# A change to a kernel

A Trainium2 kernel in raw Bass. Each change is traced through the code before it is run; then its result is given, and at the end why.

## The inputs

From the reference program:

~~~python
D_MODEL = 1024
BATCH = 1
SEQ = 512
DEPTH = 2
GRID_W = 64
CTX_LEN = 256
MLA_HEADS = 8
MLA_NOPE = 64
MLA_ROPE = 32
MLA_V = 64
MLA_QK = MLA_NOPE + MLA_ROPE
MLA_WIDTH = MLA_HEADS * MLA_V
Q_RANK = 256
KV_RANK = 128
SC_WIDTH = 256
SC_K = 3
CF_WIDTH = 256
CF_K = 31
D_MIX = MLA_WIDTH + SC_WIDTH + CF_WIDTH
IN_SPLITS = (Q_RANK, KV_RANK, MLA_ROPE, MLA_WIDTH, SC_WIDTH, SC_WIDTH, SC_WIDTH, SC_WIDTH, 2 * CF_WIDTH, CF_WIDTH)
D_IN = Q_RANK + KV_RANK + MLA_ROPE + MLA_WIDTH + 4 * SC_WIDTH + 3 * CF_WIDTH
ROPE_THETA = 10000.0
Q_BLOCK = 128
EPS = 1e-6
LN_EPS = 1e-5
DEPTH_2 = 1
HEAD_DIM = 64
N_HEADS_DIL = 8
N_HEADS_FOX = 8
D_DIL = N_HEADS_DIL * HEAD_DIM
D_FOX = N_HEADS_FOX * HEAD_DIM
D_MIX_2 = D_DIL + D_FOX
D_IN_2 = 3 * D_DIL + 3 * D_FOX + N_HEADS_FOX
DILATED_BRANCHES = ((128, 1), (512, 4), (2048, 16))
SEG = 128
BLOCK_Q = 128
N_BUCKETS = 32
MAX_DISTANCE = 2048
N_GROUPS = 4
EXPERTS_PER_GROUP = 8
N_EXPERTS = N_GROUPS * EXPERTS_PER_GROUP
D_EXPERT = 256
def setup_inputs(seed=0):
    out = dict(first_inputs(seed))
    for name, value in second_inputs(seed + 1).items():
        if name != "x":
            out[name + "_2"] = value
    return out
def setup_inputs(seed=0):
    import zlib
    import numpy as np
    out = dict(_drawn_inputs(seed))
    spreads = {}
    factors = {'q_norm_w': 8.0,
     'kv_norm_w': 5.466,
     'q_head_norm_w': 8.0,
     'k_head_norm_w': 8.0,
     'cf_conv_b': 3.1,
     'cf_ln_w': 4.962,
     'cf_ln_b': 4.354,
     'cf_pw_b': 3.43,
     'out_norm_dil_2': 4.054,
     'out_norm_fox_2': 3.52,
     'ffn_norm_2': 3.076,
     'b_router_group_2': 8.0,
     'b_router_expert_2': 8.0,
     'final_norm_2': 2.739}
    for name, (base, spread) in spreads.items():
        noise = np.random.default_rng([zlib.crc32(name.encode()), seed]).standard_normal(out[name].shape)
        drawn = base * np.exp(spread * noise) if base else spread * noise
        out[name] = __import__('jax').numpy.asarray(drawn.astype(out[name].dtype))
    for name, factor in factors.items():
        out[name] = (out[name] * factor).astype(out[name].dtype)
    return out
~~~

## The kernel

This version passes the check below. Parts that the changes do not touch are left out, as marked.

~~~python
from contextlib import ExitStack
import numpy as np
import concourse.bass as bass
from concourse import mybir
F32 = mybir.dt.float32
F32R = mybir.dt.float32r
I32 = mybir.dt.int32
U32 = mybir.dt.uint32
ACT = mybir.ActivationFunctionType
ALU = mybir.AluOpType
AX = mybir.AxisListType
NX = 512
NC = 256
NT = NX + NC
D = 1024
KT = 8
# ... lines 17 to 30 left out
    at = 0
# ... lines 32 to 38 left out
class Queue:
    def __init__(self, sem):
        self.sem, self.count, self.ops = sem, 0, []
    def __call__(self, make, *after, signal=True):
        self.ops.append((_tokens(after), make, (self.sem, 1) if signal else None))
# ... lines 44 to 46 left out
        return (self.sem, self.count)
    def dma(self, out, src, slot, *after):
        slot.count += 16
        self.ops.append((_tokens(after), lambda e: e.dma_start(out, src), (slot.sem, 16)))
        return (slot.sem, slot.count)
    def last(self):
        return (self.sem, self.count)
# ... lines 54 to 56 left out
    def run(self, e, ops, seen):
        for op in ops:
# ... lines 59 to 63 left out
            if op[0] == "guard":
# ... lines 65 to 67 left out
                with e.Else():
                    for sem, before, by in raised:
                        e.wait_ge(sem, before)
                        e.sem_inc(sem, by)
                continue
            after, make, signal = op
            for sem, value in after:
                if seen.get(sem.num, 0) < value:
                    e.wait_ge(sem, value)
                    seen[sem.num] = value
# ... lines 78 to 80 left out
class Slot:
    def __init__(self, sem):
        self.sem, self.count = sem, 0
    def token(self):
        self.count += 16
        return (self.sem, self.count)
class Buf:
    def __init__(self, ap, slot=None):
        self.ap, self.free, self.slot, self.was = ap, [], slot, None
# ... lines 90 to 92 left out
    def take(self):
        b = self.bufs.pop(0)
        assert b.free is not None, "taken before its last readers are known"
        b.was, b.free = b.free, None
        self.bufs.append(b)
        return b
# ... lines 99 to 104 left out
def _tokens(after):
    out = []
    for a in after:
        if a is None:
            continue
        if isinstance(a, tuple) and len(a) == 2 and isinstance(a[1], int):
            out.append(a)
        else:
            out += _tokens(a)
    return out
def plan(items, base, end):
    rng = np.random.default_rng(0)
    order = sorted(items, key=lambda x: (-(x[3] - x[2]), -x[1]))
# ... lines 118 to 137 left out
def setup(nc, ctx, dram):
    K = Ctx()
    K.nc, K.d = nc, dram
    sem = lambda name: ctx.enter_context(nc.semaphore(name))
    K.pe, K.act, K.dve, K.pool, K.sp = (Queue(sem(n)) for n in ("s_pe", "s_act", "s_dve", "s_pool", "s_sp"))
    K.slot = lambda name: Slot(sem(name))
    kb = 1024
    row = NT * 4
    items = [
# ... lines 147 to 156 left out
    for l, a in ((0, 0), (1, 50)):
# ... lines 158 to 160 left out
        items += [
# ... lines 162 to 165 left out
            (f"wuq{l}", 6 * kb, a + 10, end), (f"wukv{l}", 4 * kb, a + 10, end), (f"pw{l}", 2 * kb, a + 10, a + 24),
# ... lines 167 to 169 left out
            (f"ga{l}", 4 * r, a + 24, a + 30), (f"gc{l}", 2 * r, a + 24, a + 24),
            (f"qT{l}", 4 * r, a + 30, a + 30), (f"kT{l}", 4 * row, a + 30, a + 30),
            (f"P{l}", 4 * row, a + 30, a + 30), (f"PTa{l}", 12 * kb, a + 30, a + 30), (f"PTb{l}", 6 * kb, a + 30, a + 30),
            (f"PTc{l}", 4 * kb if l == 0 else 32, a + 30, a + 30), (f"og{l}", 3 * kb, a + 30, a + 30),
            (f"wo{l}", 48 * kb, a + 40, a + 42),
# ... lines 175 to 181 stand in the diff
        ("tmpf", 4 * 2 * kb, 110, 130), ("fC", 2 * kb, 110, 120), ("self", 4 * kb, 110, 110), ("sel", 4 * kb, 110, 120),
        ("vdil", 8 * kb, 100, 113), ("vfox", 8 * kb, 100, 120), ("q2", 8 * kb, 110, 120), ("k2", 8 * kb, 110, 120),
        ("tab", 3 * 2 * kb, 110, 113), ("lnn", 2 * kb, 110, 113), ("tri", 2 * kb, 110, 120),
# ... lines 185 to 191 stand in the diff
    ] + [(f"gu{i}", 16 * kb, 114 if i < 1 else 130 if i < 3 else 131 if i < 5 else 140, 199) for i in range(N_GU)] \
      + [(f"dn{i}", 8 * kb, 130 if i < 3 else 131 if i < 5 else 140, 199) for i in range(N_DN)]
    base = 16512
    K.at = plan(items, base, 229344)
    def sb(name, shape, dt=F32, where=None, skip=0):
        return nc.alloc_sbuf_tensor_at(name, shape, dt, offset=K.at[where or name] + skip)
    K.sb = sb
    return K
class Weights:
    def __init__(self, K, srcs):
        self.K, self.srcs, self.done = K, srcs, []
        self.raw = [Buf(K.sb(f"raw{i}", [128, 1024], F32, "raw", 4096 * i), K.slot(f"s_raw{i}")) for i in range(2)]
        self.hi = [Buf(K.sb(f"whi{i}", [128, 1024], F32R, "whi", 4096 * i)) for i in range(2)]
        self.lo = [Buf(K.sb(f"wlo{i}", [128, 1024], F32R, "wlo", 4096 * i)) for i in range(2)]
# ... lines 206 to 213 left out
    def split(self):
        K, i = self.K, len(self.done)
        if i >= len(self.srcs):
            return
        raw, hi, lo = self.raw[i % 2], *self.place.get(i, (self.hi[i % 2], self.lo[i % 2]))
        assert hi.free is not None and lo.free is not None
        t_hi = K.act(lambda e: e.activation(hi.ap[:, :], raw.ap[:, :], ACT.Copy), self.loaded[i], hi.free)
        t_lo = (K.dve if i in self.on_dve else K.pool)(lambda e: e.tensor_tensor(lo.ap[:, :], raw.ap[:, :], hi.ap[:, :].bitcast(F32), ALU.subtract),
                                                       self.loaded[i], t_hi, lo.free)
        raw.free = [t_hi, t_lo]
        hi.free = lo.free = None
        self.done.append((hi, lo, t_hi, t_lo))
        self.load()
# ... lines 227 to 231 left out
        hi, lo, _, _ = self.done[i]
        hi.free = lo.free = [tok]
# ... lines 234 to 236 left out
    def add(self, steps, rate, wait=0):
# ... lines 238 to 254 left out
        self.hi, self.lo, self.t_hi, self.t_lo = hi, lo, t_hi, t_lo
def mm3(K, dst, ws, xs, gap=None, order=None):
    tok = None
    order = order or list(range(len(ws)))
# ... lines 259 to 271 left out
    hi, lo, t_hi, t_lo = w
    return [Pair(hi.ap[:, 128 * k:128 * k + m], lo.ap[:, 128 * k:128 * k + m], t_hi, t_lo) for k in range(KT)]
def begin(K):
    nc, d = K.nc, K.d
    pe, act, dve, pool, sp = K.pe, K.act, K.dve, K.pool, K.sp
    sb = K.sb
    K.ident = sb("ident", [128, 128])
    K.ones = sb("ones", [128, 128])
    K.ctab = sb("ctab", [128, 4, 32])
    K.stab = sb("stab", [128, 4, 32])
    K.small = sb("small", [128, SMALL["n"]])
    K.c2T = sb("c2T", [128, KT, 32])
    K.nhalf = sb("nhalf", [128, 16])
    K.mod = sb("mod", [128, 2, 4, KT, 2])
    K.rope_w = sb("rope_w", [128, 4, 32])
    K.rope_t = sb("rope_t", [128, 4, 4, 32])
    K.stat = sb("stat", [128, 256])
    K.modrow = sb("modrow", [128, 512])
    K.t_small = sp.dma(K.small[:, :], d["small"], K.slot("s_small"))
    K.t_ident = act.dma(K.ident[:, :], d["ident"], K.slot("s_ident"))
    K.t_ones = dve(lambda e: e.memset(K.ones[:, :], 1.0))
    K.t_nhalf = dve(lambda e: e.memset(K.nhalf[:, :], -0.5))
    t = dve(lambda e: e.memset(K.c2T[:, :, :], 0.0))
    K.t_c2 = act(lambda e: e.activation(K.c2T[:, :, 0:2],
                                        K.small[:, SMALL["c"]:SMALL["c"] + 16].rearrange("p (k v) -> p k v", v=2),
                                        ACT.Silu), K.t_small, t)
    K.psum = K.ctx.enter_context(nc.psum_tensor("ps", [128, 4096], F32))
    ps = [Buf(K.psum[:, 1024 * i:1024 * i + 1024]) for i in range(4)]
    K.ps, K.px = Ring(ps[:2]), Ring(ps[2:])
    K.s_rope = K.slot("s_rope")
    K.t_mod_read = []
    K.beside = Beside()
def fence(K):
    return [q.last() for q in (K.pe, K.act, K.dve, K.pool)]
def small(K, name, l, n, i=0, cols=1):
    at = SMALL[name] + n * l + i
# ... lines 308 to 332 left out
    tok = K.pe(lambda e: e.transpose(s.ap[:, 512:640], K.modrow[:, 0:128], K.ident[:, :]), t_row, K.t_ident)
# ... lines 334 to 340 left out
    s.free = [t, t_shift]
    return [tok], [t_scale, t_shift]
def quarter_h(K, q, x, t_x, r, t_r, t_mod, tmps, hx, hT):
    rest = []
    for k in (2 * q, 2 * q + 1):
        b = tmps.take()
        b.free = []
        for v, (c, n) in enumerate(((0, NX), (NX, NC))):
            scale, shift = K.mod[:, 0, 1, k, v:v + 1], K.mod[:, 0, 0, k, v:v + 1]
# ... lines 350 to 354 left out
    for v, b, o, hi, lo, shift, t_hi in rest:
        t_lo = K.dve(lambda e, o=o, hi=hi, lo=lo, shift=shift: e.scalar_tensor_tensor(lo, o, shift, hi.bitcast(F32), ALU.add, ALU.subtract), t_hi)
        hT[v].append(Pair(hi, lo, t_hi, t_lo))
        b.free = b.free + [t_lo]
# ... lines 359 to 381 left out
    K.mod_jobs = wg, jobs, load
# ... lines 383 to 387 left out
        for at, (l, part, q) in enumerate(jobs):
# ... lines 389 to 414 left out
        K.t_mod[1] = [t_done[1, 0], t_done[1, 1]]
        K.t_gate = [t_done[0, 2], t_done[1, 2]]
    return steps()
class Norm:
    def __init__(self, K, nt, d=D, eps=EPS, nk=KT, ring=None, c=0):
        self.K, self.nt, self.d, self.eps, self.nk, self.k, self.c = K, nt, d, eps, nk, 0, c
        self.ring = ring or K.px
        self.s = self.ring.hold()
    def add(self, sq, tok):
        K, k = self.K, self.k
# ... lines 425 to 431 left out
        K, n = self.K, self.nt
        t = K.dve(lambda e: e.tensor_scalar(ms, self.s.ap[:, 0:n], 1.0 / self.d, self.eps, ALU.mult, ALU.add), self.tok, *after)
        self.s.free = [t]
        self.ring.release(self.s)
        return K.pool(lambda e: e.tensor_tensor(rstd, ms, K.nhalf[:, 0:n], ALU.pow), t, K.t_nhalf)
def across(K, rstd, t_rstd, nt, diag, t_diag_free, c=0):
# ... lines 438 to 441 left out
        tok = K.pe(lambda e, g=g, i=i: e.matmul(s.ap[:, 128 * i:128 * i + 128], K.ones[:, :], g.ap, start=True, stop=True),
                   t, s.was if i == 0 else None)
        g.free = [tok]
# ... lines 445 to 448 left out
    db.free = [t]
# ... lines 450 to 468 left out
        hi, lo = hh[:, k, c:c + n], hl[:, k, c:c + n]
# ... lines 470 to 489 left out
def tmp_ring(K, name, n, width=816):
    return Ring([Buf(K.sb(f"{name}_{i}", [128, width], F32, name, 4 * width * i)) for i in range(n)])
def first_layer_block(K, l, hT, wt, w0, tmps, head=(), after=None):
    pe, act, dve, pool, sp, d, px = K.pe, K.act, K.dve, K.pool, K.sp, K.d, K.px
    both = l == 0
# ... lines 495 to 498 left out
    sb = lambda name, shape, dt=F32: K.sb(name + str(l), shape, dt)
# ... lines 500 to 504 left out
    after = after or fence(K)
# ... lines 506 to 512 left out
        K.t_tab = [sp.dma(K.ctab[:, :, :], d["ctab"], K.slot("s_ctab")), sp.dma(K.stab[:, :, :], d["stab"], K.slot("s_stab"))]
# ... lines 514 to 527 left out
        ws = pairs or tile_pairs(wt.get(i), m)
        ws2 = [Pair(p.hi, p.lo, [p.t_hi, s.was], p.t_lo) for p in ws[:1]] + ws[1:]
        tok = mm3(K, dst, ws2, hT, beside.gap)
# ... lines 531 to 539 left out
        t2 = act(lambda e: e.activation(b.ap[:, 0:nn], s.ap[:, 0:nn], ACT.Square), tok, b.was)
        s.free = [t2]
# ... lines 542 to 571 left out
        s.free = b.free = [t]
# ... lines 573 to 594 left out
        buf.free = [t_hi, t_lo]
# ... lines 596 to 634 left out
        s.free = [t_g[j]]
    t_q, t_k, t_v = [None] * 6, [None] * 6, [None] * 6
    def rope(x, i, q):
# ... lines 638 to 644 left out
        def go(t):
            b = tmps.take()
            o = b.ap[:, 0:32 * h].rearrange("p (h c) -> p h c", c=32)
            for a in range(2):
                t1 = pool(lambda e, a=a: e.tensor_tensor(o[:, :, 16 * a:16 * a + 16], x[:, :, 16 - 16 * a:32 - 16 * a],
                                                         sn[:, 16 * a:16 * a + 16].unsqueeze(1).to_broadcast([128, h, 16]), ALU.mult), t, st.t_rope, b.was)
            t2 = pool(lambda e: e.tensor_tensor(x, x, cs, ALU.mult), t1)
            t3 = pool(lambda e: e.tensor_tensor(x, x, o, ALU.add), t2)
# ... lines 653 to 655 left out
    def qkv():
# ... lines 657 to 667 left out
        for i in range(6):
# ... lines 669 to 714 left out
            t2 = dve(lambda e, i=i, ff=ff: e.tensor_tensor(kN[:, i, :, 0:64], kN[:, i, :, 0:64], ff[:, 8:16].unsqueeze(2).to_broadcast([128, 8, 64]), ALU.mult), t, t_kc)
            if has_q:
                t = dve(lambda e, i=i, ff=ff: e.tensor_tensor(qN[:, i, :, :], qN[:, i, :, :], ff[:, 0:8].unsqueeze(2).to_broadcast([128, 8, QK]), ALU.mult), t1, t_qc)
            t3 = rope(krN[:, i:i + 1, :], i, False)(t_kr2[i])
# ... lines 719 to 726 left out
        K.free_rope = [pool.last()]
    def layer_norm():
# ... lines 729 to 737 left out
        for k in range(2):
            b = tmps.hold()
            for c, n, o in zc:
                t = dve(lambda e, s=s, k=k, c=c, n=n, o=o: e.scalar_tensor_tensor(
                    z[:, k, o:o + n], s.ap[:, c:c + n], -1.0 / 256, z[:, k, o:o + n], ALU.mult, ALU.add), tok)
                t2 = act(lambda e, b=b, k=k, c=c, n=n, o=o: e.activation(b.ap[:, c:c + n], z[:, k, o:o + n], ACT.Square), t, b.was)
            sq.append((b, t2))
        s.free = [t]
        (b0, ta), (b1, tb) = sq
        t2 = pool(lambda e: e.tensor_tensor(b1.ap[:, 0:nn], b1.ap[:, 0:nn], b0.ap[:, 0:nn], ALU.add), ta, tb)
        b0.free = [t2]
# ... lines 749 to 752 left out
        b1.free = [nz.add(b1.ap, t2)]
# ... lines 754 to 759 left out
        for k in range(2):
            for c, n, o in zc:
                t = dve(lambda e, k=k, c=c, n=n, o=o: e.tensor_tensor(z[:, k, o:o + n], z[:, k, o:o + n], rb.ap[:, c:c + n], ALU.mult), t_rb)
                t_zs[k] = act(lambda e, k=k, n=n, o=o: e.activation(z[:, k, o:o + n], z[:, k, o:o + n], ACT.Silu,
                                                                   scale=small(K, "ln_w", l, 2, k), bias=small(K, "ln_b", l, 2, k)), t)
        rb.free = [t]
# ... lines 766 to 782 left out
    for at, (name, i) in enumerate(TILES):
        if at == TILES.index(("sc_in", 0)):
            beside.drain(st.mod) if both else None
# ... lines 786 to 795 left out
        s, tok = product(w0 + at, cols=all_segs if name == "ckv" else segs)
# ... lines 797 to 829 left out
    K.free_stat = fence(K)
    attention(K, l, st.qN, st.kN, st.vN, t_q, t_k, t_v, ga, t_g, yp)
    return yp
def attention(K, l, qN, kN, vN, t_q, t_k, t_v, ga, t_g, yp):
    pe, act, dve, pool = K.pe, K.act, K.dve, K.pool
    both = l == 0
    n_own = NT if both else NX
    sm = float(np.float32(QK) ** np.float32(-0.5))
    after = [pe.last(), act.last(), dve.last(), pool.last()]
    ring = lambda name, n, shape: Ring([Buf(K.sb(f"{name}{l}_{i}", [128, *shape], F32, f"{name}{l}", 4 * int(np.prod(shape)) * i)) for i in range(n)])
# ... lines 840 to 842 left out
    PTc = ring("PTc", 2, (2, 256)) if both else None
    for r in (P, PT0, PT1, gate) + ((PTc,) if both else ()):
        for b in r.bufs:
            b.free = after
    ps = K.psum
    S2 = [Buf(ps[:, o:o + NT]) for o in (0, 1024)]
    G = Ring([Buf(ps[:, 512 * i:512 * i + 512]) for i in range(4, 8)])
    for b in S2 + G.bufs:
# ... lines 851 to 856 stand in the diff
    units = [(h, i) for h in range(HEADS) for i in range(per)]
    heads, Pn, PTs = {}, {}, {}
    rests = []
    def finish_turns():
        while rests:
# ... lines 862 to 884 left out
    def scores(u):
# ... lines 886 to 903 left out
        P_ = P.take()
# ... lines 905 to 907 left out
        for j in range(n):
            t1 = act(lambda e, j=j: e.activation(P_.ap[:, w * j:w * j + w], s.ap[:, w * j:w * j + w], ACT.Exp, bias=stat[:, c0 + j:c0 + j + 1],
                                                 accum_out=stat[:, c0 + 2 + j:c0 + 3 + j]), t, P_.was)
        s.free = [t1]
# ... lines 912 to 941 left out
        P_.free = [tok]
# ... lines 943 to 960 left out
        s.free = [t]
        yh, yl = ya[i // 4]
        hi, lo = (y[:, p, c % NX:c % NX + n] for y in (yh, yl))
        t_hi = act(lambda e: e.activation(hi, b.ap[:, 0:n], ACT.Copy), t, after)
# ... lines 965 to 998 left out
def out_pass(K, l, seg, c, n, wt, w0, yp, src, dst, acc, tmps, after, last, side=None):
    pe, act, dve, pool = K.pe, K.act, K.dve, K.pool
    out = []
    for f in range(KT):
        s = K.ps.take()
        ws = tile_pairs(wt.get(w0 + f))
# ... lines 1005 to 1010 left out
        x, t_x, done = src(f)
# ... lines 1012 to 1031 left out
def first_block(K):
    pe, act, dve, pool, sp, d, sb = K.pe, K.act, K.dve, K.pool, K.sp, K.d, K.sb
# ... lines 1034 to 1037 left out
    for i in range(4):
        t_xc += 2 * [sp.dma(xc[:, 2 * i:2 * i + 2, :], d["xc"][:, 2 * i:2 * i + 2, :], K.slot(f"s_xc{i}"))]
    wq = [sb(f"wmod0_{i}", [128, KT, 512], F32, *(("wgate2", 16384 * i - 16384) if i else ("wmod0", 0))) for i in range(3)]
    load = lambda q, *after: sp.dma(wq[q % 3][:, :, :], d["w_mod0"][q], K.slot(f"s_mod{q}"), *after)
    t_wq = [load(0)]
    w_in, w_out = [], []
    srcs = []
    for l in range(2):
        w_in.append(len(srcs))
        srcs += [d["w_in"][l, i] for i in range(len(TILES))]
        w_out.append(len(srcs))
# ... lines 1049 to 1054 stand in the diff
    srcs += [d["w_out2"][k] for k in range(KT)]
    wt = K.wt = Weights(K, srcs)
    wt.on_dve = tuple(range(58,69))+(83,85,87)
    for b in wt.hi + wt.lo:
        b.free = []
    for i in (2, 3):
        wt.place[i] = tuple(Buf(sb(f"wx{i}{p}", [128, 1024], F32R, "wx", 4096 * (2 * i - 4 + j))) for j, p in enumerate("hl"))
# ... lines 1062 to 1085 left out
    rows = quarter_mod(K, wq[0], t_wq[0], [])
# ... lines 1087 to 1096 left out
    for q in range(4):
# ... lines 1098 to 1101 left out
        if q < 3:
            rows = quarter_mod(K, wq[(q + 1) % 3], t_wq[q + 1], K.t_mod_read)
            if q < 2:
                for j in (2 * q + 2, 2 * q + 3):
                    K.mod_jobs[0][j].free = [rows[1]]
                    K.mod_jobs[2](j)
        toks.append(quarter_product(K, q, places[1], tile_pairs(wt.done[1]), hT))
        if q < 3:
            K.t_mod_read, t_mod = quarter_columns(K, q + 1, rows[0], rows[2])
            t_h = quarter_h(K, q + 1, xc, t_xc, rb.ap, t_rb, t_mod, tmps, hx, hT)
        toks.append(quarter_product(K, q, places[2], tile_pairs(wt.done[2]), hT))
    K.t_mod = [None, None]
    for i in range(HEAD):
        wt.release(i, toks[i])
# ... lines 1116 to 1122 stand in the diff
    tmps = K.tmps = tmp_ring(K, "tmpc", 5)
    for b in xr.bufs + tmps.bufs:
        b.free = after
    def source(c, n):
        ahead = []
        def load(f):
            if f < KT:
                b = xr.take()
                ahead.append((b, act.dma(b.ap[:, 0:n], d["xc"][:, f, c:c + n], b.slot, b.was)))
# ... lines 1132 to 1145 left out
    hx = [[sb(f"h{c}{p}1", [128, KT, n], F32R) for p in "hl"] for c, n in (("x", NX), ("c", NC))]
    steps = next_h(K, acc, t_acc, 4, 0, NX, lambda k: x1[:, k, :], t_x1, 0, hx[0], 1, tmps, 0, after, hT[0])
    acc_c = sb("accc", [128, NC])
    t_xc1, t_acc = out_pass(K, 0, 1, 0, NC, wt, w_out[0], yp, source(NX, NC), lambda f: xc1[:, f, :], acc_c[:, :], tmps, after, True,
                            lambda f: [next(steps, None) for _ in range((0, 1, 1, 1, 2, 2, 2, 2)[f])])
    for _ in steps:
        pass
    wt.limit = w_out[1] + 2
    K.beside.add(next_h(K, acc_c, t_acc, 2, 0, NC, lambda k: xc1[:, k, :], t_xc1, 1, hx[1], 1, tmps, 32, fence(K), hT[1]), 1)
    yp = first_layer_block(K, 1, hT, wt, w_in[1], tmps)
# ... lines 1156 to 1166 stand in the diff
    stat, wt, w0 = K.stat, K.wt, K.w2
    after = fence(K)
    place_out(K, 1, K.w_out[1], after)
    tmps = tmp_ring(K, "tmpe", 5)
    for b in tmps.bufs:
        b.free = after
    small2 = K.small2 = sb("small2", [128, SMALL2["n"]])
    t_small2 = K.t_small2 = sp.dma(small2[:, :], d["small2"], K.slot("s_small2"))
    acc = [sb(f"acc_{i}", [128, 256], F32, "acc2", 1024 * i) for i in range(2)]
    hh, hl = sb("hh2", [128, KT, NX], F32R), sb("hl2", [128, KT, NX], F32R)
    halves, t_x, steps = [[], []], [None, None], [None, None]
# ... lines 1178 to 1192 left out
    xN = sb("xN", [128, T2, D])
# ... lines 1194 to 1202 left out
    for i in range(2):
        places = [(K.ps, K.px)[i].take() for _ in range(2)]
        hT = halves[i]
        for kk in range(8):
            hi, lo, t_hi, t_lo = wt.get(w0 + kk)
            which, k2_ = kk // 4, kk % 4
            for t_ in range(2):
                c = slice(256 * i + 128 * t_, 256 * i + 128 * t_ + 128)
                o = places[t_].ap[:, 512 * which:512 * which + 512]
                for j in range(2):
                    x = hT[2 * k2_ + j]
                    for p, (a, b, need) in enumerate(((x.hi, hi, (x.t_hi, t_hi, places[t_].was)), (x.lo, hi, (x.t_lo,)), (x.hi, lo, (t_lo,)))):
                        last = k2_ == 3 and j == 1 and p == 2
# ... lines 1216 to 1248 left out
    tri, lnn = sb("tri", [128, 512]), sb("lnn", [128, 512])
# ... lines 1250 to 1316 left out
    def forget():
        fa, fb, fc = tmps.hold(), tmps.hold(), tmps.hold()
        A, B_, C_ = fa.ap[0:8, :], fb.ap[0:8, :], fc.ap[0:8, :]
# ... lines 1320 to 1325 left out
        t2 = dve(lambda e: e.tensor_scalar(C_, A, -1.0, 0.0, ALU.mult, ALU.max), fc.was)
# ... lines 1327 to 1338 left out
        t1 = dve(lambda e: e.tensor_tensor(B_, C_, fC[0:8, :].bitcast(F32), ALU.subtract), t_c)
        yield
        t2 = act(lambda e: e.activation(fC[32:40, :], B_, ACT.Copy), t1, t0)
# ... lines 1342 to 1353 left out
    def scores(u):
# ... lines 1355 to 1368 left out
        P_ = P.take()
# ... lines 1370 to 1431 left out
    t_x = list(t_xN)
    wo = []
    def out_product(half, t_, c):
        s = bk.take()
        cols = slice(128 * t_, 128 * t_ + 128)
        for k in range(4 * half, 4 * half + 4):
            y, w = yp[k], wo[k][c]
            for q, (a, b, need) in enumerate(((y.hi[:, cols], w.hi, (y.t_hi, w.t_hi, s.was)), (y.lo[:, cols], w.hi, (y.t_lo,)), (y.hi[:, cols], w.lo, (w.t_lo,)))):
                last = k == 4 * half + 3 and q == 2
# ... lines 1441 to 1524 left out
def last_part(K, xN, t_x, product, small2, t_small2):
    pe, act, dve, pool, sp, d, sb, stat, bk = K.pe, K.act, K.dve, K.pool, K.sp, K.d, K.sb, K.stat, K.bk
    M = K.moe
# ... lines 1528 to 1538 left out
    R = room_for_choice(K, after)
# ... lines 1540 to 1586 left out
    def rows(t_, b):
# ... lines 1588 to 1592 left out
    def both(t_, c):
# ... lines 1594 to 1661 left out
def room_for_choice(K, after):
    R = Ctx()
# ... lines 1664 to 1666 left out
    def new(*shape, dt=None):
        n = int(np.prod(shape))
        v = rt[:, at.n:at.n + n]
        at.n += n
        assert at.n <= 4096
        if dt:
            v = v.bitcast(dt)
        if len(shape) == 2:
            v = v.rearrange("p (a b) -> p a b", b=shape[1])
        if len(shape) == 3:
            v = v.rearrange("p (a b c) -> p a b c", b=shape[1], c=shape[2])
        return v
# ... lines 1679 to 1689 left out
def choose(K, R, t_, t):
    act, dve, M = K.act, K.dve, K.moe
    const = lambda name, m: M.rc[:, RC[name]:RC[name] + m]
# ... lines 1693 to 1696 left out
    tt = lambda out, x, y, op, *after: dve(lambda e: e.tensor_tensor(out, x, y, op), after)
    ts = lambda out, x, s1, s2, op0, op1, *after: dve(lambda e: e.tensor_scalar(out, x, s1, s2, op0, op1) if op1 else e.tensor_scalar(out, x, s1, None, op0), after)
# ... lines 1699 to 1736 left out
    t2 = dve(lambda e: e.reciprocal(s4, s4), t_e)
    t = act(lambda e: e.activation(ed, ed, ACT.Exp), t)
    t2 = tt(g1, m4, s4, ALU.mult, t2, t_m)
# ... lines 1740 to 1747 left out
def place(K, R, chosen):
    pe, dve, pool, M, bk, new = K.pe, K.dve, K.pool, K.moe, K.bk, R.new
    const = lambda name, n: M.rc[:, RC[name]:RC[name] + n]
    over = lambda v, m: v.unsqueeze(2).to_broadcast([128, v.shape[1], m])
    along = lambda v, m: v.unsqueeze(1).to_broadcast([128, m, v.shape[1]])
    fl = lambda v: v.rearrange("p a b -> p (a b)")
    w12 = R.w12
    tt = lambda out, x, y, op, *after: dve(lambda e: e.tensor_tensor(out, x, y, op), after)
    red = lambda out, x, op, *after: dve(lambda e: e.tensor_reduce(out, x, AX.X, op), after)
    ts = lambda out, x, s1, s2, op0, op1, *after: dve(lambda e: e.tensor_scalar(out, x, s1, s2, op0, op1) if op1 else e.tensor_scalar(out, x, s1, None, op0), after)
    copy = lambda out, x, *after: dve(lambda e: e.tensor_copy(out, x), after)
    warm = bk.hold()
    def keep_warm(t):
        pe(lambda e: e.matmul(warm.ap[:, 0:128], K.ones[:, :], K.ones[:, :], start=True, stop=True), t, warm.was, signal=False)
        return t
    last = chosen[3]
# ... lines 1764 to 1768 left out
    tri, ones = M.rc[:, RC["tri"]:RC["tri"] + 128], K.ones[:, :]
# ... lines 1770 to 1782 left out
    ctl, eq = new(2 + MORE), new(MORE, NE)
    G, H = new(T2, NE), new(T2, NE)
    slot, (whole, low, hi) = new(2 * T2), (new(2 * T2, dt=U32) for _ in range(3))
    M.ctl = K.sb("ctl", [128, 2 + MORE], I32)
    more = lambda: next(last, None)
    t1 = keep_warm(tt(cmp, over(cnt, 4), along(const("thr", 4), NE), ALU.is_gt, tok))
    t2 = tt(G, at3, along(const("past64", NE), T2), ALU.is_gt, tok)
    more()
    t1 = keep_warm(red(nb, cmp, ALU.add, t1))
    t2 = dve(lambda e: e.scalar_tensor_tensor(fl(G), fl(G), 64.0, place_at, ALU.mult, ALU.add), t2)
    t_inc = t1 = dve(lambda e: e.tensor_tensor_scan(inc[:, 1:NE + 1], K.ones[:, 0:NE], nb, 0.0, ALU.mult, ALU.add), t1)
    t3 = tt(H, at3, along(const("past128", NE), T2), ALU.is_gt, tok)
    more()
    t1 = keep_warm(dve(lambda e: e.scalar_tensor_tensor(far, inc[:, 0:NE], 128.0, const("over", NE), ALU.mult, ALU.add), t1, R.t_zero))
# ... lines 1797 to 1801 left out
    t1 = keep_warm(tt(fl(G), fl(G), fl(H), ALU.add, t1, t2))
    t4 = tt(p16, p16, const("pow2", PAIRS), ALU.mult, t4)
    MM = R.M.rearrange("p w t e -> p w (t e)")
    t1 = keep_warm(tt(MM, MM, along(fl(G), 2), ALU.mult, t1))
    more()
    more()
    t4 = red(ctl[:, 0:1], p16, ALU.add, t4)
    t1 = keep_warm(red(slot, R.M.rearrange("p w t e -> p (w t) e"), ALU.add, t1))
    t4 = [t4, copy(ctl[:, 1:2], inc[:, NE:NE + 1], t_inc)]
# ... lines 1811 to 1836 stand in the diff
        keep_warm(tok)
    warm.free = [pe.last()]
    bk.release(warm)
WARM = 20
def buffers(K, after, name, n, shape=(D,), slots=True):
    out = []
    for i in range(n):
        b = Buf(K.sb(f"{name}{i}", [128, *shape], F32, name, 4096 * i), K.slot(f"s_{name}{i}") if slots else None)
# ... lines 1845 to 1847 left out
def inputs_of_experts(K, after):
    M = K.moe
# ... lines 1850 to 1854 left out
class Guarded:
    def __init__(self, queues):
        self.at = [(q, len(q.ops)) for q in queues]
    def close(self, test):
        for q, start in self.at:
# ... lines 1860 to 1863 left out
            n = raises(body, q.sem)
            q.ops.append(("guard", test, body, [(q.sem, q.count - n, n)] if n else []))
def raises(ops, sem):
    n = 0
    for op in ops:
        if op[0] == "guard":
            n += sum(by for _, _, by in op[3])
        elif op[0] != "register" and op[2] and op[2][0].num == sem.num:
            n += 1
    return n
def experts(K, xN, t_x, out):
    pe, act, dve, pool, sp, d, M, sb = K.pe, K.act, K.dve, K.pool, K.sp, K.d, K.moe, K.sb
    E, bk = M.experts, K.bk
    start = fence(K) + [M.t_list, M.t_h2d]
    for q in (pe, act, dve, pool, sp):
        q.ops.append(("register", "pairs", M.ctl[0:1, 0:1], M.t_ctl, 2 ** PAIRS - 1))
        q.ops.append(("register", "more", M.ctl[0:1, 1:2], M.t_ctl, MORE))
# ... lines 1881 to 1888 stand in the diff
        pool.ops.append((_tokens([b.was, M.t_tok, M.t_h2d]), lambda e: e.indirect_dma_start(
            out=b.ap[:, :], out_offset=None, in_=M.h2d, in_offset=bass.IndirectOffsetOnAxis(ap=M.tok[:, g:g + 1], axis=0),
            bounds_check=NX - 1, oob_is_err=False), (slot.sem, 16)))
        return b, t
    def turn_x(b, t, x=None):
        x = x or XT.take()
        for c in range(2):
            s = bk.take()
            for k in range(4):
                tok = pe(lambda e, s=s, c=c, k=k: e.transpose(s.ap[:, 128 * k:128 * k + 128], b.ap[:, 512 * c + 128 * k:512 * c + 128 * k + 128], K.ident[:, :]),
                         t, s.was, signal=k == 3)
            src = s.ap[:, :].rearrange("p (k q) -> p k q", q=128)
            if c:
                t1 = act(lambda e, src=src: e.activation(x.ap[:, 4:8, :], src, ACT.Copy), tok, x.was)
            else:
                t0 = t1 = dve(lambda e, src=src: e.tensor_copy(x.ap[:, 0:4, :], src), tok, x.was)
            s.free = [t1]
        b.free = [tok]
        return x, [t0, t1]
    def owner(g):
        for t_ in range(T2):
            t = dve(lambda e, t_=t_: e.tensor_scalar(own[:, t_, :], M.iota[:, :], 128.0 * t_ - NONE, M.own[:, g:g + 1], ALU.add, ALU.is_equal), t_own[0], M.t_list)
        return t
# ... lines 1912 to 1919 stand in the diff
    def add(t_, c, t_at, t_y):
        s, o = bk.take(), slice(512 * c, 512 * c + 512)
        x = xN[:, t_, o]
        pe(lambda e: e.matmul(s.ap[:, :], own[:, t_, :], hi[:, o], start=True, stop=False), t_y[c][0], t_at, s.was, signal=False)
# ... lines 1924 to 1934 stand in the diff
        for k in range(KT):
            for i, (gu, t_gu, dn, t_dn) in enumerate(ws):
                o = slice(n * i, n * i + n)
                tok = pe(lambda e, k=k, o=o, gu=gu: e.matmul(s.ap[o, :], x.ap[:, k, o], gu[:, k, :], start=k == 0, stop=k == KT - 1, skip_group_check=True),
                         t_x_, t_gu, s.was, signal=k == KT - 1 and i == len(ws) - 1)
        x.free = [tok]
        t = act(lambda e: e.activation(he[j][:, :], s.ap[:, 0:256], ACT.Silu), tok, t_he[j])
        t = dve(lambda e: e.tensor_tensor(he[j][:, :], s.ap[:, 256:512], he[j][:, :], ALU.mult), t)
        s.free = [t]
        return t
# ... lines 1945 to 1952 left out
    def down(t, ws, emit):
        n = 128 // len(ws)
        ts = []
        for c in range(2):
            s = bk.take()
            for k in range(2):
                for i, (gu, t_gu, dn, t_dn) in enumerate(ws):
                    o = slice(n * i, n * i + n)
                    tok = pe(lambda e, s=s, k=k, o=o, dn=dn, c=c: e.matmul(s.ap[o, :], heT[:, k, o], dn[:, k, 512 * c:512 * c + 512], start=k == 0, stop=k == 1, skip_group_check=True),
                             t, t_dn, s.was, signal=k == 1 and i == len(ws) - 1)
            ts.append(emit(c, s, tok))
            s.free = [ts[-1]]
        t_heT[0] = tok
# ... lines 1966 to 1972 stand in the diff
        g.close(test)
        for b in bk.bufs:
            if b.free is not before[id(b)]:
                b.free = [before[id(b)], b.free]
        for now, was in zip(readers, read_before):
            now[:] = [[x, y] for x, y in zip(was, now)]
        return got
    crowded = lambda i: lambda r: ((r["pairs"] >> i) & 1) > 0
    second = {}
    def gather2(i):
        st = second[i] = Ctx()
        b = xg2.take()
# ... lines 1985 to 2005 stand in the diff
            b = xg.take()
            firsts.append(gather(b, 2 * len(firsts), b.slot))
    gather1()
    gather1()
    for b in E.gu[5:] + E.dn[5:]:
        b.free = start + [x[1] for x in firsts]
    E.load(3)
    empty(K, xg2, start)
    gather2(0)
# ... lines 2015 to 2020 stand in the diff
        s_up.was = s_up.free
        if i + 1 < PAIRS:
# ... lines 2023 to 2041 stand in the diff
        def load(e, dst, src):
            v = e.value_load(M.ctl[0:1, 2 + n:3 + n], min_val=0, max_val=NE - 1)
            return e.dma_start(dst, src[bass.ds(v, 1)].rearrange("o p k c -> (o p) k c"))
        s_far = [K.slot(f"s_far_{n}{c}") for c in range(3)]
        t = [s_.token() for s_ in s_far[0:2]]
# ... lines 2047 to 2053 stand in the diff
            g = Guarded((pe, act, dve, pool, sp))
# ... lines 2055 to 2082 stand in the diff
            for j in range(2):
                add(t_ + j, c, t_at, t_y)
# ... lines 2085 to 2090 stand in the diff
    finish(2, t2)
    finish(3, t3)
    sp.ops.append((_tokens(t_out), lambda e: None, None))
def buckets(dist):
    d32 = np.maximum(dist, 1).astype(np.float32)
    large = 16 + (np.log(d32 / np.float32(16)) / np.float32(np.log(128.0)) * np.float32(16)).astype(np.int32)
    return np.where(dist < 16, dist, np.minimum(large, 31))
def host(inputs):
# ... lines 2099 to 2153 left out
    t2 = lambda c: w[:, c:c + 128].reshape(KT, 128, 128).transpose(1, 0, 2).reshape(128, 1024)
# ... lines 2155 to 2164 left out
    gu = np.concatenate([f("w_expert_gate_2")[0], f("w_expert_up_2")[0]], 2)
    out["w_gu"] = gu.reshape(NE, KT, 128, 2 * DE).transpose(0, 2, 1, 3)
    out["w_dn"] = f("w_expert_down_2")[0].reshape(NE, 2, 128, D).transpose(0, 2, 1, 3)
    rc = np.zeros((128, RC["all"]), np.float32)
    e = np.arange(NE)
    rc[:, 0:4] = 4 - np.arange(4)
    rc[:, 4:36] = 32 - e
    rc[:, 36:40] = 128 * np.arange(1, 5) + 0.5
    base = 256 * (e // 2) + 64 * (e % 2)
    rc[:, RC["base"]:RC["base"] + NE] = base / 128
    rc[:, RC["past64"]:RC["past64"] + NE] = base + 63.5
# ... lines 2176 to 2182 stand in the diff
    out["iota"] = np.broadcast_to(np.arange(128, dtype=np.float32), (128, 128))
    rc[:, RC["bias"]:RC["bias"] + 36] = np.concatenate([f("b_router_group_2")[0], f("b_router_expert_2")[0]])
    out["rc"] = rc
    out["w_f"] = w[:, 3072:3080].reshape(KT, 128, 8).transpose(1, 0, 2)
    sel = np.zeros((128, 8, 128), np.float32)
# ... lines 2188 to 2222 left out
~~~

## The check

Each version is built for the chip and then run in the instruction-level simulator with its race detector on. The run must end, and the outputs must be finite and agree with the reference within bounds. A version can fail by a data race, a semaphore race, a deadlock, NaN or inf, wrong values, a read of memory that it has not written, or a refusal by the build. The simulator fills memory that was never written with NaN and refuses most reads of bytes that still belong to an earlier tile.

## Change 1, to the kernel above

~~~diff
--- before.py
+++ after.py
@@ -175,7 +175,7 @@
             (f"yax{l}", 16 * kb, a + 30, a + 40 + 2 * l), (f"ysx{l}", 8 * kb, a + 20, a + 40 + 2 * l), (f"ypx{l}", 8 * kb, a + 24, a + 40 + 2 * l),
         ]
         if l == 0:
-            items += [("yac0", 8 * kb, 30, 42), ("ysc0", 4 * kb, 20, 42), ("ypc0", 4 * kb, 24, 42)]
+            items += [("zero", 4 * kb, 30, 30), ("yac0", 8 * kb, 30, 42), ("ysc0", 4 * kb, 20, 42), ("ypc0", 4 * kb, 24, 42)]
     items += [
         ("small2", 4 * SMALL2["n"], 0, 199), ("xN", 16 * kb, 100, 199), ("hh2", 16 * kb, 92, 113), ("hl2", 16 * kb, 92, 113),
         ("wf", 256, 92, 110), ("wfh", 256, 92, 110), ("wfl", 256, 92, 110),
@@ -185,7 +185,7 @@
         ("P2", 6 * 2 * kb, 110, 120), ("PT2", 16 * kb, 110, 120),
         ("y2hd", 8 * kb, 110, 120), ("y2ld", 8 * kb, 110, 120), ("y2hf", 8 * kb, 110, 130), ("y2lf", 8 * kb, 110, 130),
         ("wo2d", 32 * kb, 114, 120), ("wo2f", 32 * kb, 114, 130),
-        ("row1", 4 * kb, 130, 139), ("kept", 4 * (3 * (GROUPS + MORE) + 8), 130, 199), ("ctl", 64, 130, 199), ("iota", 512, 130, 199),
+        ("row1", 4 * kb, 130, 139), ("kept", 4 * (3 * (GROUPS + MORE) + 2 * STORED + PAIRS + 8), 130, 199), ("ctl", 64, 130, 199), ("iota", 512, 130, 199),
         ("h2N", 12 * kb, 130, 139), ("xT", 8 * kb, 130, 139), ("wr", 8 * 36 * 4, 130, 139), ("rt", 16 * kb, 130, 139), ("rc", 4 * RC["all"], 130, 139),
         ("xg", 2 * 4 * kb, 131, 149), ("xg2_", 4 * kb, 140, 149), ("XT", 4 * kb, 140, 149),
         ("he", 3 * kb, 140, 149), ("own", 2 * kb, 140, 199), ("Y", 2 * 4 * kb, 140, 199),
@@ -851,6 +851,10 @@
         b.free = after
     ya = [[K.sb(f"ya{c}{l}{i}", [128, 4, n], F32R, f"ya{c}{l}", 16 * n * i) for i in range(2)] for c, n in ((("x", NX), ("c", NC)) if both else (("x", NX),))]
     stat = K.stat
+    if both:
+        zero = K.sb("zero", [128, D])
+        t = pool(lambda e: e.memset(zero[:, :], 0.0), after)
+        K.t_zero = K.sp.dma(K.moe.ybuf.rearrange("(p c) n -> p c n", c=8), zero[:, :].unsqueeze(1).to_broadcast([128, 8, D]), K.slot("s_zero"), t)
     qs = stat[:, 60:61]
     t_qs = dve(lambda e: e.tensor_scalar(qs, small(K, "qh_w", l, 1), sm, None, ALU.mult), after, K.t_small)
     per = 5 if both else 4
@@ -1049,6 +1053,7 @@
         srcs += [d["w_out"][l, i] for i in range(KT)]
     K.w_out = w_out
     M = K.moe = Ctx()
+    M.ybuf = K.nc.dram_tensor("ybuf", [2 * NX, D], F32).ap()
     M.h2d = K.nc.dram_tensor("h2d", [NX, D], F32).ap()
     K.w2 = len(srcs)
     srcs += [d["w_in2"][i] for i in range(24)]
@@ -1116,7 +1121,7 @@
     rb.free = [t_h]
     tmps.release(rb)
     yp = first_layer_block(K, 0, hT, wt, w_in[0], tmps, list(zip(places, toks)), after)
-    after = fence(K)
+    after = fence(K) + [K.t_zero]
     place_out(K, 0, w_out[0], after)
     x1, xc1 = sb("x1", [128, KT, NX]), sb("xc1", [128, KT, NC])
     xr = Ring([Buf(sb(f"xr_{i}", [128, NX], F32, "xr", 4 * NX * i), K.slot(f"s_xr{i}")) for i in range(3)])
@@ -1156,11 +1161,12 @@
     return x1, t_x1, yp
 NE, DE = 32, 256
 PAIRS, GROUPS = 16, 32
+STORED = 8
 N_GU, N_DN = 7, 6
 MORE = 7
 BIG = 1.0e30
 T2 = 4
-RC = dict(desc4=0, desc32=4, thr=36, base=40, over=72, ids=104, pow2=112, past64=128, bias=160, tri=196, nth=324, past128=363, all=395)
+RC = dict(desc4=0, desc32=4, thr=36, base=40, over=72, ids=104, pow2=120, past64=136, bias=168, tri=204, nth=332, past128=371, all=403)
 NONE = 4096.0
 def second_block(K, x1, t_x1, yp, out):
     pe, act, dve, pool, sp, d, sb, nc = K.pe, K.act, K.dve, K.pool, K.sp, K.d, K.sb, K.nc
@@ -1811,26 +1817,28 @@
     t1 = copy(whole, slot, t1)
     t_low = ts(low, whole, 127, None, ALU.bitwise_and, None, t1)
     t_hi = keep_warm(ts(hi, whole, 7, None, ALU.logical_shift_right, None, t1))
-    g = GROUPS + MORE
+    g, r = GROUPS + MORE, 2 * STORED
     s3 = bk.take()
     n = 2 * T2
-    ones_at, here, what = new(n, 128), new(n, g), new(n, 2, g)
-    that = lambda q, w, v: q(lambda e: e.tensor_tensor(what[:, :, w, :], here, over(v, g), ALU.mult), t2, R.t_w)
+    ones_at, here, what = new(n, 128), new(n, g), new(n, 2 * g + r)
+    that = lambda q, at, m, v: q(lambda e: e.tensor_tensor(what[:, :, at:at + m], here[:, :, 0:m], over(v, m), ALU.mult), t2, R.t_w)
     t2 = keep_warm(tt(here, along(const("nth", g), n), over(hi, g), ALU.is_equal, t_hi))
-    t3 = [that(pool, 1, fl(w12))]
+    t3 = [that(pool, g, g, fl(w12)), that(pool, 2 * g, r, const("ids", 2 * n)[:, n:])]
     t1 = keep_warm(tt(ones_at, along(M.iota[:, :], n), over(low, 128), ALU.is_equal, t_low, M.t_iota))
-    t3.append(keep_warm(that(dve, 0, const("ids", n))))
+    t3.append(keep_warm(that(dve, 0, g, const("ids", n))))
     for j in range(n):
-        tok = pe(lambda e, j=j: e.matmul(s3.ap[:, 0:2 * g], ones_at[:, j, :], what[:, j, :, :].rearrange("p w g -> p (w g)"), start=j == 0, stop=j == n - 1),
+        tok = pe(lambda e, j=j: e.matmul(s3.ap[:, 0:2 * g + r], ones_at[:, j, :], what[:, j, :], start=j == 0, stop=j == n - 1),
                  t1, t3, s3.was if j == 0 else None, signal=j == n - 1)
     t5 = tt(eq, along(inc[:, 1:NE + 1], MORE), over(const("nth", MORE), NE), ALU.is_le, t_inc)
     t5 = red(ctl[:, 2:2 + MORE], eq, ALU.add, t5)
     t5 = ts(ctl[:, 2:2 + MORE], ctl[:, 2:2 + MORE], float(NE - 1), None, ALU.min, None, t5)
     M.t_ctl = copy(M.ctl[:, :], ctl, t4, t5)
-    kept = K.sb("kept", [128, 3 * g + 8])
-    M.tok, M.own, M.w, M.norm = kept[:, 0:g].bitcast(U32), kept[:, g:2 * g], kept[:, 2 * g:3 * g], kept[:, 3 * g:]
+    kept = K.sb("kept", [128, 3 * g + r + PAIRS + 8])
+    M.tok, M.own, M.w, M.row = kept[:, 0:g].bitcast(U32), kept[:, g:2 * g], kept[:, 2 * g:3 * g], kept[:, 3 * g:3 * g + r].bitcast(U32)
+    M.norm, M.tick = kept[:, 3 * g + r:3 * g + r + 8], kept[:, 3 * g + r + 8:]
     M.t_tok = ts(M.tok, s3.ap[:, 0:g], NONE, None, ALU.add, None, tok, R.after)
     copy(M.own, s3.ap[:, 0:g], tok)
+    ts(M.row, s3.ap[:, 2 * g:2 * g + r], NONE, None, ALU.add, None, tok)
     M.t_list = copy(M.w, s3.ap[:, g:2 * g], tok)
     s3.free = [M.t_list]
     for i in range(WARM):
@@ -1881,8 +1889,10 @@
     bufs = lambda *a: buffers(K, start, *a)
     xg, xg2, XT = M.xg, bufs("xg2_", 1, (D,), False), bufs("XT", 1, (KT, 128), False)
     hi, lo, own = sb("yh", [128, D], F32R, "Y"), sb("yl", [128, D], F32R, "Y", 4096), sb("own", [128, T2, 128], F32R)
+    Y = [sb(f"Y{j}", [128, D], F32, "Y", 4096 * j) for j in range(2)]
+    x_more = [Buf(sb(f"XT2{j}", [128, KT, 128], F32, "Y", 4096 * j)) for j in range(2)]
     he, heT = [sb(f"he{j}", [128, 256], F32, "he", 1024 * j) for j in range(2)], sb("heT", [128, 2, 128], F32, "he", 2048)
-    t_he, t_heT, t_parts, t_own = [start, start], [start], [start], [start]
+    t_he, t_heT, t_Y, t_own = [start, start], [start], [start, start], [start]
     t_x = list(t_x)
     def gather(b, g, slot):
         t = slot.token()
@@ -1912,8 +1922,8 @@
     def split(g, t_y):
         def emit(c, s, tok):
             o, w = slice(512 * c, 512 * c + 512), M.w[:, g:g + 1]
-            t_hi = act(lambda e: e.activation(hi[:, o], s.ap[:, :], ACT.Copy, scale=w), tok, t_parts[0], M.t_list)
-            t_lo = dve(lambda e: e.scalar_tensor_tensor(lo[:, o], s.ap[:, :], w, hi[:, o].bitcast(F32), ALU.mult, ALU.subtract), tok, t_hi, t_parts[0])
+            t_hi = act(lambda e: e.activation(hi[:, o], s.ap[:, :], ACT.Copy, scale=w), tok, t_Y[0], M.t_list)
+            t_lo = dve(lambda e: e.scalar_tensor_tensor(lo[:, o], s.ap[:, :], w, hi[:, o].bitcast(F32), ALU.mult, ALU.subtract), tok, t_hi, t_Y[1])
             t_y.append((t_hi, t_lo))
             return t_lo
         return emit
@@ -1924,11 +1934,24 @@
         tok = pe(lambda e: e.matmul(s.ap[:, :], own[:, t_, :], lo[:, o], start=False, stop=True), t_y[c][1])
         t_x[t_] = dve(lambda e: e.tensor_tensor(x, s.ap[:, :], x, ALU.add), tok, t_x[t_])
         s.free = [t_x[t_]]
-        t_parts[0] = t_own[0] = tok
+        t_Y[0] = t_Y[1] = t_own[0] = tok
     def add_all(t_at, t_y):
         for c in range(2):
             for t_ in range(T2):
                 add(t_, c, t_at, t_y)
+    def store(g, j):
+        def emit(c, s, tok):
+            o, w = slice(512 * c, 512 * c + 512), M.w[:, g:g + 1]
+            if c:
+                return dve(lambda e: e.tensor_scalar(Y[j][:, o], s.ap[:, :], w, None, ALU.mult), tok, t_Y[j], M.t_list)
+            return act(lambda e: e.activation(Y[j][:, o], s.ap[:, :], ACT.Copy, scale=w), tok, t_Y[j], M.t_list)
+        return emit
+    def scatter(g, j, slot, *after):
+        t = slot.token()
+        pool.ops.append((_tokens(after + (K.t_zero,)), lambda e: e.indirect_dma_start(
+            out=M.ybuf, out_offset=bass.IndirectOffsetOnAxis(ap=M.row[:, g:g + 1], axis=0), in_=Y[j][:, :], in_offset=None,
+            bounds_check=2 * NX - 1, oob_is_err=False), (slot.sem, 16)))
+        return t
     def up(x, t_x_, ws, j=0, s=None):
         n = 128 // len(ws)
         s = s or bk.take()
@@ -1966,7 +1989,7 @@
         return ts
     def guarded(queues, test, body):
         before = {id(b): b.free for b in bk.bufs}
-        readers = (t_he, t_heT, t_parts, t_own)
+        readers = (t_he, t_heT, t_Y, t_own)
         read_before = [list(t) for t in readers]
         g = Guarded(queues)
         got = body()
@@ -1985,21 +2008,20 @@
         g = Guarded((pool,))
         st.x = gather(b, 2 * i + 1, K.slot(f"s_second{i}"))
         g.close(crowded(i))
-    x_more = Buf(sb("XT2", [128, KT, 128], F32, "Y", 4096))
-    def up_more(rows, ws):
-        x_more.was = t_parts[0]
-        t = up(*turn_x(*rows, x_more), ws, 1)
-        t_parts[0] = pe.last()
-        return t
-    def down_more(t, ws, g):
+    def second_group(g, rows, ws, j=1):
+        x_more[j].was = t_Y[j]
+        t = up(*turn_x(*rows, x_more[j]), ws, 1)
+        t_Y[j] = pe.last()
         t = turn_up(t, 1)
+        if g < 2 * STORED:
+            ts = down(t, ws, store(g, j))
+            t_Y[j] = pool(lambda e: e.memset(M.tick[:, g // 2:g // 2 + 1], 0.0), scatter(g, j, K.slot(f"s_stored{g}"), ts))
+            return
         t_at, t_y = owner(g), []
         down(t, ws, split(g, t_y))
         add_all(t_at, t_y)
-    def more_up(i, ws):
-        second[i].t = guarded((pe, act, dve), crowded(i), lambda: up_more(second[i].x, ws))
-    def more_down(i, ws):
-        guarded((pe, act, dve), crowded(i), lambda: down_more(second[i].t, ws, 2 * i + 1))
+    def more(i, ws):
+        guarded((pe, act, dve) + ((pool,) if i < STORED else ()), crowded(i), lambda: second_group(2 * i + 1, second[i].x, ws, i % 2))
     firsts = []
     def gather1():
         if len(firsts) < PAIRS:
@@ -2015,6 +2037,7 @@
     x = turn_x(*firsts[0])
     gather1()
     s_up, s_turn = bk.hold(), bk.hold()
+    s_Y, stored = [K.slot(f"s_Y{j}") for j in range(2)], [None, None]
     for i in range(PAIRS):
         ws = E.pair(i)
         t = up(*x, ws, 0, s_up)
@@ -2023,19 +2046,28 @@
             x = turn_x(*firsts[i + 1])
             gather1()
         if i:
-            t_y = []
-            down(t_down, ws_down, split(2 * i - 2, t_y))
-            add_all(t_at, t_y)
-            more_down(i - 1, ws_down)
+            if i <= STORED:
+                j = (i - 1) % 2
+                t_Y[j] = stored[j] = scatter(2 * i - 2, j, s_Y[j], down(t_down, ws_down, store(2 * i - 2, j)))
+            else:
+                t_y = []
+                down(t_down, ws_down, split(2 * i - 2, t_y))
+                add_all(t_at, t_y)
             E.load(E.release("dn", i - 1, pe.last()))
-        more_up(i, ws)
+        more(i, ws)
         E.load(E.release("gu", i, pe.last()))
         if i + 1 < PAIRS:
             gather2(i + 1)
             t_down, ws_down = turn_up(t, 0, s_turn), ws
             s_turn.was = s_turn.free
-            t_at = owner(2 * i)
-    more_down(i, ws)
+            t_at = owner(2 * i) if i >= STORED else None
+        if i == PAIRS - 3:
+            free, spare = [pe.last()], lambda w, n: f"{w}{(2 * i + n) % len(E.gu if w == 'gu' else E.dn)}"
+            yin = [Buf(sb(f"yin{t_}", [128, 2, D], F32, spare("gu", t_ // 2), 8192 * (t_ % 2))) for t_ in range(T2)]
+            for t_, b in enumerate(yin):
+                b.tok = sp.dma(b.ap[:, :, :], M.ybuf[256 * t_:256 * t_ + 256, :].rearrange("(p c) n -> p c n", c=2), K.slot(f"s_yin{t_}"), free, stored)
+        if i == STORED:
+            stored = [stored, pool.last()]
     w_gu, w_dn = E.place("gu", 2 * PAIRS).ap, E.place("dn", 2 * PAIRS).ap
     def far(n):
         after = [pe.last()]
@@ -2047,7 +2079,7 @@
         sp.ops.append((_tokens(after), lambda e: load(e, w_gu[:, :, :], d["w_gu"]), (s_far[0].sem, 16)))
         sp.ops.append(([], lambda e: load(e, w_dn[:, :, :], d["w_dn"]), (s_far[1].sem, 16)))
         ws = [(w_gu, t[0], w_dn, t[1])]
-        down_more(up_more(gather(xg2.take(), GROUPS + n, s_far[2]), ws), ws, GROUPS + n)
+        second_group(GROUPS + n, gather(xg2.take(), GROUPS + n, s_far[2]), ws)
     def all_far():
         far(0)
         for n in range(1, MORE):
@@ -2055,28 +2087,34 @@
             far(n)
             g.close(lambda r, n=n: r["more"] > n)
     guarded((pe, act, dve, pool, sp), lambda r: r["more"] > 0, all_far)
-    free = [pe.last()]
-    spare = lambda w, n: f"{w}{(2 * PAIRS + n) % len(E.gu if w == 'gu' else E.dn)}"
-    row2 = sb("row2", [128, D], F32, spare("dn", 0))
-    t_row2 = sp.dma(row2[:, :], d["rows"][:, 1, :], K.slot("s_row2"), free)
-    y = [sb(f"y{t_}", [128, 2, D], F32, spare("gu", t_ // 2), 8192 * (t_ % 2)) for t_ in range(T2)]
+    row2 = sb("row2", [128, D], F32, spare("dn", 1))
+    t_row2 = sp.dma(row2[:, :], d["rows"][:, 1, :], K.slot("s_row2"), [pe.last()])
     ms, rs = M.norm[:, 0:4], M.norm[:, 4:8]
     t_out = []
     def squares(t_):
         m, r = ms[:, t_:t_ + 1], rs[:, t_:t_ + 1]
-        t = act(lambda e: e.activation(y[t_][:, 0, :], xN[:, t_, :], ACT.Square, accum_out=m), t_x[t_], free)
+        t = act(lambda e: e.activation(yin[t_].ap[:, 0, :], xN[:, t_, :], ACT.Square, accum_out=m), t_x[t_])
         t = pool(lambda e: e.tensor_scalar(m, m, 1.0 / D, EPS, ALU.mult, ALU.add), t)
         return pool(lambda e: e.tensor_tensor(r, m, K.nhalf[:, 0:1], ALU.pow), t)
     def finish_apart(t_, t):
-        o = y[t_][:, 1, :]
-        t_y = pool(lambda e: e.tensor_tensor(o, xN[:, t_, :], row2[:, :], ALU.mult), t_x[t_], t_row2, free)
+        o = yin[t_].ap[:, 1, :]
+        t_y = pool(lambda e: e.tensor_tensor(o, xN[:, t_, :], row2[:, :], ALU.mult), t_x[t_], t_row2)
         t = act(lambda e: e.activation(o, o, ACT.Copy, scale=rs[:, t_:t_ + 1]), t, t_y)
         t_out.append(sp.dma(out[128 * t_:128 * t_ + 128, :], o, K.slot(f"s_out{t_}"), t))
     def finish(t_, t):
-        o = y[t_][:, 1, :]
+        o = yin[t_].ap[:, 1, :]
         t = dve(lambda e: e.scalar_tensor_tensor(o, xN[:, t_, :], rs[:, t_:t_ + 1], row2[:, :], ALU.mult, ALU.mult), t, t_row2)
         t_out.append(sp.dma(out[128 * t_:128 * t_ + 128, :], o, K.slot(f"s_out{t_}"), t))
+    def rows_sum(t_):
+        y = yin[t_].ap
+        return pool(lambda e: e.tensor_tensor(y[:, 0, :], y[:, 0, :], y[:, 1, :], ALU.add), yin[t_].tok)
+    def take_in(t_, t):
+        x, y = xN[:, t_, :], yin[t_].ap[:, 0, :]
+        t_x[t_] = dve(lambda e: e.tensor_tensor(x, x, y, ALU.add), t, t_x[t_])
+    rows = [rows_sum(t_) for t_ in range(T2)]
     t_down, t_at, t_y = turn_up(t, 0, s_turn), owner(2 * i), []
+    take_in(0, rows[0])
+    take_in(1, rows[1])
     down(t_down, ws, split(2 * i, t_y))
     for t_ in (0, 2):
         for c in range(2):
@@ -2085,6 +2123,8 @@
         if t_ == 0:
             finish_apart(0, squares(0))
             t1 = squares(1)
+            take_in(2, rows[2])
+            take_in(3, rows[3])
     t2 = squares(2)
     finish(1, t1)
     t3 = squares(3)
@@ -2176,7 +2216,7 @@
     rc[:, RC["past128"]:RC["past128"] + NE] = base + 127.5
     rc[:, RC["over"]:RC["over"] + NE] = 128 * GROUPS - 128 - 64 - base - 0
     tok = 128 * np.arange(T2)[None, :] + np.arange(128)[:, None]
-    rc[:, RC["ids"]:RC["ids"] + 2 * T2] = np.concatenate([tok, tok], 1) - NONE
+    rc[:, RC["ids"]:RC["ids"] + 4 * T2] = np.concatenate([tok, tok, 2 * tok, 2 * tok + 1], 1) - NONE
     rc[:, RC["pow2"]:RC["pow2"] + PAIRS] = 2.0 ** np.arange(PAIRS)
     rc[:, RC["nth"]:RC["nth"] + GROUPS + MORE] = np.arange(GROUPS + MORE)
     rc[:, RC["tri"]:RC["tri"] + 128] = np.arange(128)[:, None] < np.arange(128)[None, :]
~~~

### Trace

1. Hunks in order:
- 175: tile `zero`, 4 KiB per partition, stage 30.
- 185: `kept` grows by 2*8+16 words.
- 851: Pool memset of `zero`, SP DMA into `ybuf`, token `K.t_zero`.
- 1053: DRAM `ybuf` [1024, 1024].
- 1116: `K.t_zero` joins `after`.
- 1156: `STORED`; `RC` offsets move.
- 1811: `what` becomes [n, 2g+r]; new `M.row`, `M.tick`.
- 1881: `Y`, two `x_more` in region "Y"; `t_Y` replaces `t_parts`.
- 1912, 1924: `split`, `add` use `t_Y`; new `store`, `scatter`.
- 1966, 1985: one `second_group` replaces the split more-functions.
- 2015, 2023: the loop stores early groups; `yin` loads at i = 13; `spare` moves into the loop.
- 2047: far calls.
- 2055: `row2` at `spare("dn", 1)`; `rows_sum`, `take_in`.
- 2085, 2176: `take_in` calls; host ids.

2. `zero`: the memset waits `after`, the DMA waits the memset, and `after = fence(K) + [K.t_zero]` guards later occupants. The view `"(p c) n -> p c n", c=8` gives 128x8x1024, matching the source with its step-0 middle dimension; a DMA source may repeat. `K.moe` is assigned before `first_layer_block` runs. This closes by tokens.

3. Constants: g = 39, r = 16, n = 8. `ids` at 104 needs 16, so `pow2=120`; 16 more gives 136, 32 gives 168, 36 gives 204, 128 gives 332, 39 gives 371, 32 gives 403. The host writes 16 id columns. The matmul output is 94 columns, inside a bank. `what[:, :, 78:94]` is written by Pool from `here[:, :, 0:16]`. `kept` is 117+16+16+8 = 157 words: `M.row` 117..132, `M.norm` 133..140, `M.tick` 141..156. `g // 2` for g = 1..15 stays below 16. The growth of `what` in `rt` cannot be totalled, since part of `place` is left out.

4. Scatter rows: a listed token gives 2*tok or 2*tok+1, at most 1023. An unused slot gives 0+4096, beyond `bounds_check=2 * NX - 1`, with `oob_is_err=False`. Destination indices are unique, because each (token, choice) has one slot. `M.row` is written before `M.t_list` on the same DVE queue; the later `M.t_list` token covers it if that queue's increments follow FIFO order, and `ts_` writes through `store` depend on `M.t_list`. This is as expected.

5. Are `Y[0]`, `Y[1]`, `hi`, `lo` and the `x_more` buffers, all sharing bytes, ordered? At i = 1, j = 0: `store(0, 0)` waits `t_Y[0]`, then `t_Y[0]` becomes the scatter token (s_Y0 at 16). `more(1)` uses j = 1: `x_more[1].was = t_Y[1]`, then PE, then store, then scatter, then a Pool memset carrying the completion out as a queue token. i = 2 uses j = 1 after that token. The skipped branch raises Pool's own semaphore in `Else`; `guarded` merges old and new `t_Y`. At i = 8, `scatter(14, 1)` runs, and `more(8)` has g = 17 and takes the `split` path: hi waits `t_Y[0]`, lo waits `t_Y[1]`. Each reuse has its token. `t_Y[j] = pe.last()` also covers the transposed operand.

6. Is every scatter complete before `yin` loads? The unguarded tokens are in `stored` (s_Y0 from i = 7, s_Y1 from i = 8); `stored = [stored, pool.last()]` at i = 8 adds the last tick, which follows guarded scatters 1..15. The loads at i = 13 wait on these.

7. Where does `yin` sit? `spare` computes `f"{w}{(2 * i + n) % len(...)}"`. The list is built at i = 13: (26+0)%7 = 5 and (27)%7 = 6. With expert e in slot e mod 7, these are experts 26 and 27, whose gate/up products, second group included, precede `free = [pe.last()]`. Experts 28..31 take 0..3 and the far expert 32 takes 4. No collision here.

8. Is `row2` as safe? It calls `spare("dn", 1)` after the loop. The lambda has no default for `i`; it reads the enclosing `i` when called. That `i` is now 15, not 13, and nothing between the loop and this call rebinds it (`far`, `all_far` use n). The name is (2*15+1)%6 = 1, so `dn1`. At i = 13 it would have been 27%6 = 3, the slot of finished expert 27.

9. Who owns `dn1`? `E.place` is left out, but the old text used `(2 * PAIRS + n) % len(...)` beside `E.place("dn", 2 * PAIRS)`, so slots rotate by expert number: pair 15 holds experts 30 and 31 in dn0 and dn1, and far ones use 32%6 = 2. The old `row2` was in 32%6 = 2, the finished far slot.

10. Is expert 31's down weight still needed? Pair 15's first group goes down after the loop: `down(t_down, ws, split(2 * i, t_y))`, with `ws = E.pair(15)`. `down` reads `dn[:, k, 512 * c:512 * c + 512]` for both k. `row2` covers [128, 1024] F32, 4 KiB, i.e. the k = 0 half of dn1. Its DMA waits only `[pe.last()]`, issued before that `down`; those matmuls wait on `t`, `t_dn` and `s.was`, none being `t_row2`. Every later wait on `t_row2` is in the finish functions. So an SP DMA write and PE reads of the same bytes are unordered. The Trainium skill's DMA page gives the completion semaphore as the ordering a kernel author has; none connects these two.

11. The remaining tail: `rows_sum` waits `yin[t_].tok`; `take_in` waits the sum and `t_x`; `squares` overwrites plane 0 after `t_x[t_]`; `finish` writes plane 1 through later dependences. New operands are SBUF or DVE/ACT reads of PSUM; Pool touches no PSUM. Nothing else stands out.

12. Ranking: the `row2` DMA against the last `down` is unconditional, outside any guard, and does not depend on routing. A race detector should report it there. The forecast is a data race on dn1, resting on the late-bound `i` and on the modular placement inferred from the printed lines.

Verdict before the run: it fails with a data race (chance of passing: 6 in 100).

### Result

The version failed with a data race.

~~~text
RaceCondition: Single-core race (core 0)
WRITE(row2_347) without proper synchronization with prior op WRITE(dn1_312) that updates s_dn1 to 96, but this WRITE only waited on s_dn1 >= 80. Both are SDMA packets (numbered per (queue, engine) ring, over the whole run, in the order their producers registered them): prior is packets on HWDGE queue of SP (qSPDynamicHW) engines 0,1,2,3,4,5,6,7,8,9,10,11,12,13,14,15 (#208 on engine 0); current is packets on HWDGE queue of SP (qSPDynamicHW) engines 0,1,2,3,4,5,6,7,8,9,10,11,12,13,14,15 (#213 on engine 0): same ring (engine 0), but no packet from #208 up to (not including) #213 carries DMB or WB [cut]
Prior Instruction I-889 :  SP DMACopy wait:S[s_gu3]>=80 out=[dt.float32@dn1_312_set:[[2048, 128], [1, 2048]]] in=[dt.float32@in_w_dn_dram_set+8126464:[[2048, 128], [1, 2048]]] queue=qSPDynamicHW mode=Copy oob_is_err=True cce_op=AluOpType.bypass single_packet=False ant_dge_precooked=True  update:S[s_dn1]+=16
Current Instruction I-1130 :  SP DMACopy wait:S[s_pe]>=1096 out=[dt.float32@row2_347_set:[[1024, 128], [1, 1024]]] in=[dt.float32@in_rows_dram_set+1024:[[2048, 128], [1, 1024]]] queue=qSPDynamicHW mode=Copy oob_is_err=True cce_op=AluOpType.bypass single_packet=False ant_dge_precooked=True  update:S[s_row2]+=16
~~~

## Trying a fix

Steps 8 to 10 found it. `dn1_312` at offset 8126464 = 31 * 262144 is expert 31's load, the sixth into `dn1`, hence `s_dn1` 96; 80 is expert 25's. `row2_347` waits only on `s_pe`. Number 2 in `spare` restores the baseline's slot, 32 % 6 = 2.

~~~diff
--- before.py
+++ after.py
@@ -2088,5 +2088,5 @@
             g.close(lambda r, n=n: r["more"] > n)
     guarded((pe, act, dve, pool, sp), lambda r: r["more"] > 0, all_far)
-    row2 = sb("row2", [128, D], F32, spare("dn", 1))
+    row2 = sb("row2", [128, D], F32, spare("dn", 2))
     t_row2 = sp.dma(row2[:, :], d["rows"][:, 1, :], K.slot("s_row2"), [pe.last()])
     ms, rs = M.norm[:, 0:4], M.norm[:, 4:8]
~~~

With i = 15 the name becomes `dn2`, the far experts' slot, and `pe.last()` after the far guard covers its last matmul reads, as in the version that passed. Expert 31's weights in `dn1` stay whole for the final `down`. The `yin` tiles lie in `gu5` and `gu6`, so nothing new overlaps. The remaining risk is a fault in the tail or the scatter path that this race hid. Chance of passing: 88 in 100.

The patched version passed the check.

The run confirms that `row2` on dn2 clears the race and that the check finds no second fault behind it; the patched version was not run on a chip. The patch cures the fault: the load and last reads of expert 31's weights no longer meet another write. It gives up nothing of the change. That dn2 is the far slot was inferred, since `E.place` is left out. `spare` still reads the late `i`, which matters for any call added after the loop.

## Why change 1 failed

The rule is in the code: `spare` reads `i` when it is called, and Python's lambda does not freeze it. Before the change `spare` used the constant `2 * PAIRS`, which named the far slot, whose users precede the awaited `pe.last()`.

A chip could be harmed: the DMA page says that a later DMA on the same queue does not wait for an earlier one's write to land, and, apart from that pair, `row2` can overwrite the k = 0 half of dn1 before the last `down` reads it (not run).

The trace in hindsight. Step 8 decided it, by calling `spare("dn", 1)` with the late `i` = 15 and reaching dn1; steps 9 and 10 gave the owner and the missing wait. Step 12 expected the report on the last `down`, and the message names another pair.

Step 10 set the `row2` write against the PE reads; the message pairs it with the load of dn1, which the trace did not name. The awaited `pe.last()` does not cover that load, since outside the guards the first PE wait on its `t_dn` is in the last `down`. Both pairs lie on dn1, and both come from the late `i`. Step 9 inferred the slot rotation because `E.place` is left out; the message confirms it for dn1, which holds expert 31. Step 3 left the `rt` total open; the patched version keeps those lines, and its pass closes that doubt.

To carry over. When a helper that picks a reused buffer is moved inside a loop and closes over the loop variable, evaluate it at each call with the value of that moment, and check that the last user of the resulting slot precedes the token the new write waits on.
